# A change to a kernel

A Trainium2 kernel in Tile. Each change is traced through the code before it is run; then its result is given, and at the end why.

## The inputs

From the reference program:

~~~python
D_MODEL = 1024
BATCH = 1
SEQ = 1024
DEPTH = 1
CHUNK = 64
D_MIX = D_MODEL
GLA_W = D_MIX // 2
GLA_HEADS = 4
GLA_DV = GLA_W // GLA_HEADS
GLA_DK = GLA_DV // 2
GLA_QK_W = GLA_HEADS * GLA_DK
GLA_GATE_RANK = 16
GLA_GATE_TAU = 16.0
HGRN_W = D_MIX // 4
HGRN_HEADS = 4
HGRN_DV = HGRN_W // HGRN_HEADS
HGRN_DK = 64
HGRN_QK_W = HGRN_HEADS * HGRN_DK
SB_W = D_MIX - GLA_W - HGRN_W
SB_HEADS = 4
SB_DH = SB_W // SB_HEADS
SB_BLOCK = 128
IN_WIDTHS = (GLA_QK_W, GLA_QK_W, GLA_W, GLA_GATE_RANK, GLA_W,
             HGRN_QK_W, HGRN_QK_W, HGRN_W, HGRN_W,
             SB_W, SB_W, SB_W, SB_W)
D_IN = sum(IN_WIDTHS)
EPS = 1e-6
ATT_HEADS = 8
ATT_KV_HEADS = 2
ATT_HEAD_DIM = 64
ATT_GROUP = ATT_HEADS // ATT_KV_HEADS
WINDOW = 128
BLOCK = 128
ML_HEADS = 4
ML_HEAD_DIM = 128
ML_CHUNK = 64
CONV_WIDTH = 4
MEM_LEN = 256
X_HEADS = 4
X_HEAD_DIM = 128
N_GROUPS = 4
EXPERTS_PER_GROUP = 8
N_EXPERTS = N_GROUPS * EXPERTS_PER_GROUP
TOP_K = 2
D_EXPERT = 512
MOE_BLOCK = 128
def setup_inputs(seed=0):
    out = dict(first_inputs(seed))
    for name, value in second_inputs(seed + 1).items():
        if name != "x":
            out[name + "_2"] = value
    return out
def setup_inputs(seed=0):
    import zlib
    import numpy as np
    out = dict(_drawn_inputs(seed))
    spreads = {}
    factors = {'b_gla_gate': 3.055,
     'conv_b_2': 7.19,
     'norm_att_out_2': 3.36,
     'norm_ml_out_2': 3.345,
     'norm_cross_2': 8.0,
     'norm_mem_2': 8.0,
     'b_router_group_2': 30.904,
     'b_router_expert_2': 40.912,
     'norm_final_2': 7.913,
     'norm_ffn_2': 8.0}
    for name, (base, spread) in spreads.items():
        noise = np.random.default_rng([zlib.crc32(name.encode()), seed]).standard_normal(out[name].shape)
        drawn = base * np.exp(spread * noise) if base else spread * noise
        out[name] = __import__('jax').numpy.asarray(drawn.astype(out[name].dtype))
    for name, factor in factors.items():
        out[name] = (out[name] * factor).astype(out[name].dtype)
    return out
~~~

## The kernel

This version passes the check below. Parts that the changes do not touch are left out, as marked.

~~~python
import math
from contextlib import ExitStack
import concourse.bass as bass
import concourse.tile as tile
from concourse import mybir
from concourse._compat import with_exitstack
from concourse.masks import make_identity
F32 = mybir.dt.float32
F32R = mybir.dt.float32r
I32 = mybir.dt.int32
U8 = mybir.dt.uint8
BF16 = mybir.dt.bfloat16
AF = mybir.ActivationFunctionType
ALU = mybir.AluOpType
AX = mybir.AxisListType
PSUM = bass.MemoryType.PSUM
EPS = 1e-6
S = 1024
D = 1024
HALF = 512
LEVELS = (64, 32, 16, 8, 4, 2)
@with_exitstack
# ... lines 23 to 29 left out
):
    nc = tc.nc
    pe, act, dve, pool, sp = nc.tensor, nc.scalar, nc.vector, nc.gpsimd, nc.sync
    def A(o, i, f, **kw):
        act.activation(out=o, in_=i, func=f, **kw)
    def TT(o, a, b, op, eng=None):
        (eng or dve).tensor_tensor(out=o, in0=a, in1=b, op=op)
    def TS(o, a, s1, op0, s2=None, op1=None, eng=None):
        if op1 is None:
            (eng or dve).tensor_scalar(out=o, in0=a, scalar1=s1, scalar2=None, op0=op0)
        else:
            (eng or dve).tensor_scalar(out=o, in0=a, scalar1=s1, scalar2=s2, op0=op0, op1=op1)
    def STT(o, a, s, b, op0, op1, **kw):
        dve.scalar_tensor_tensor(out=o, in0=a, scalar=s, in1=b, op0=op0, op1=op1, **kw)
    def show(name, ap, view=lambda d: d):
        if dbg is not None and name in dbg:
            sp.dma_start(out=view(dbg[name]), in_=ap)
    MUL, ADD, SUB, MAX, MIN, POW, DIV = (
        ALU.mult, ALU.add, ALU.subtract, ALU.max, ALU.min, ALU.pow, ALU.divide)
    act.preload_act_table_set("natural_log_exp_and_others")
    def mkpool(name, stack=None, bufs=1, **kw):
        return (stack or ctx).enter_context(tc.tile_pool(name=name, bufs=bufs, reuse_waits="tile", **kw))
    const = mkpool("const")
    ps_stack = ExitStack()
    ps = [mkpool("ps", ps_stack, space=PSUM)]
    def bank(tag, bufs):
        return ps[0].tile([128, 512], F32, name=tag, tag=tag, bufs=bufs)
    def mmb():
        return bank("mm", 2)
    def tpb():
        return bank("tp", 2)
    def atb():
        return bank("tp", 2)
    def atb2():
        return ps[0].tile([128, 2, 512], F32, name="at2", tag="at2", bufs=2)
    ident = const.tile([128, 128], F32, name="ident")
    make_identity(nc, ident)
    cols = const.tile([128, 128], F32, name="cols")
    ncol = [0]
    def col(n):
        a = cols[:, ncol[0]:ncol[0] + n]
        ncol[0] += n
        return a
    def vec_cols(v, n):
        a = col(n)
        sp.dma_start(out=a, in_=v.rearrange("(k p) -> p k", p=128))
        return a
    st = mkpool("st")
    front = ExitStack()
    wp = mkpool("wp", front)
    big = mkpool("big", front)
    nx = mkpool("nx", front)
    def split(hi, lo, src, scale=None):
        if scale is None:
            A(hi, src, AF.Copy)
            TT(lo, src, hi.bitcast(F32), SUB)
        else:
            A(hi, src, AF.Identity, scale=scale)
            STT(lo, src, scale, hi.bitcast(F32), MUL, SUB)
    def slab(parts, k, n):
        raw = wp.tile([128, 1024], F32, name="raw", tag="raw", bufs=2)
        rv = raw[:, 0:k * n].rearrange("p (k n) -> p k n", k=k)
        o = 0
        for part in parts:
            w = part.shape[-1]
            sp.dma_start(out=rv[:, :, o:o + w], in_=part)
            o += w
        hi = wp.tile([128, 1024], F32R, name="whi", tag="whi", bufs=2)
        lo = wp.tile([128, 1024], F32R, name="wlo", tag="wlo", bufs=2)
        with tc.high_priority():
            split(hi[:, 0:k * n], lo[:, 0:k * n], raw[:, 0:k * n])
        return (hi[:, 0:k * n].rearrange("p (k n) -> p k n", k=k),
                lo[:, 0:k * n].rearrange("p (k n) -> p k n", k=k))
    def kview(w):
        return w.rearrange("(k p) n -> p k n", p=128)
    def mm3(o, l, r, start, stop):
        pe.matmul(out=o, lhsT=l[0], rhs=r[0], start=start, stop=False)
        pe.matmul(out=o, lhsT=l[0], rhs=r[1], start=False, stop=False)
        pe.matmul(out=o, lhsT=l[1], rhs=r[0], start=False, stop=stop)
    def fslice(n=HALF):
        t = big.tile([128, 2, HALF], F32R, name="fs", tag="fs", bufs=NB)
        return t[:, 0, 0:n], t[:, 1, 0:n]
    NB = 13
    def proj_fm(hT, parts, n=128, k=8):
        w = slab(parts, k, n)
        o = mmb()
        for i in range(k):
            mm3(o[0:n, 0:hT[i][0].shape[-1]], (w[0][:, i], w[1][:, i]), hT[i], i == 0, i == k - 1)
        return o
    def proj_tm(hT, w, c0, done, kk=8, n=256):
        nt = hT[0][0].shape[-1] // 128
        step = 4
        ws = [slab([kview(w)[:, k0:k0 + step, c0:c0 + n]], step, n) for k0 in range(0, kk, step)]
        for j in range(nt // 2):
# ... lines 124 to 130 left out
            done(j, o)
    def transpose4(o, srcs):
        for j, s in enumerate(srcs):
            pe.transpose(o[0:s.shape[-1], j * 128:j * 128 + s.shape[0]], s, ident[0:s.shape[0], 0:s.shape[0]])
    ones = const.tile([128, 1], F32, name="ones")
    pool.memset(ones, 1.0)
    mhalf = const.tile([128, 8], F32, name="mhalf")
    pool.memset(mhalf, -0.5)
    def rsq(o, ms, n):
        TS(o, ms, EPS, ADD, eng=pool)
        TT(o, o, mhalf[0:o.shape[0], 0:n], POW, eng=pool)
    def rstd_of(xt, n, junk):
        ss = st.tile([128, 1], F32, name="ss", tag="ss", bufs=4)
        A(junk, xt, AF.Square, scale=float(n) ** -0.5, accum_out=ss)
        r = st.tile([128, 1], F32, name="rstd", tag="rstd", bufs=4)
        rsq(r, ss, 1)
        return r
    def feat(srcs, scale=None, bias=None, n=HALF, kk=8):
        out_ = []
        for k in range(kk):
            o = tpb()
            transpose4(o, [s[:, k * 128:(k + 1) * 128] for s in srcs])
            src = o[:, 0:n]
            hi, lo = fslice(n)
            if bias is not None:
                t = st.tile([128, 512], F32, name="ft", tag="ft", bufs=2)
                TS(t[:, 0:n], src, scale[:, k:k + 1], MUL, bias[:, k:k + 1], ADD)
                split(hi, lo, t[:, 0:n])
            else:
                split(hi, lo, src, None if scale is None else scale[:, k:k + 1])
            out_.append((hi, lo))
        return out_
    def rows_of(h, t, n=1):
        return slice(h * HALF + t * 128, h * HALF + (t + n) * 128)
    def load_rows(src, h, n=4, tag="xt", bufs=4, p=None):
        xr = []
        for t in range(n):
            xt = (p or nx).tile([128, D], F32, name=tag, tag=tag, bufs=bufs)
            sp.dma_start(out=xt, in_=src[rows_of(h, t), :])
            xr.append(xt)
        return xr
    rms = const.tile([128, 2, 8], F32, name="rms")
    def resid_out(h, yT, w, kk, src, dst, kind, mul=None, pre=None):
        sq = st.tile([128, 4, 4], F32, name="sqs", tag="sqs", bufs=2)
        for n in range(4):
            cs_ = slice(n * 256, (n + 1) * 256)
            def done(j, b, n=n, cs_=cs_):
                xp = nx.tile([128, 2, 256], F32, name="xp", tag="xp", bufs=3)
                rs = rows_of(h, 2 * j, 2)
                sp.dma_start(out=xp, in_=src[rs, cs_].rearrange("(a p) n -> p a n", p=128))
                if pre is not None:
                    pre(xp, 2 * j, cs_)
                if mul is not None:
                    tmp = st.tile([128, 2, 256], F32, name="ot", tag="ft", bufs=2)
                    TT(tmp, b, mul[:, None, cs_].to_broadcast([128, 2, 256]), MUL)
                    TT(xp, xp, tmp, ADD)
                else:
                    TT(xp, b, xp, ADD)
                for a in range(2):
                    A(junk_tile()[:, 0:256], xp[:, a], AF.Square, scale=float(D) ** -0.5,
                      accum_out=sq[:, 2 * j + a, n:n + 1])
                pool.dma_start(out=dst[rs, cs_].rearrange("(a p) n -> p a n", p=128), in_=xp)
            proj_tm(yT, w, n * 256, done, kk=kk)
        r = rms[:, kind, 4 * h:4 * h + 4]
        dve.reduce_sum(out=r, in_=sq, axis=AX.X)
        rsq(r, r, 4)
    def junk_tile():
        return st.tile([128, 1024], BF16, name="junk", tag="junk", bufs=1)
    u_d = tc.dram_tile([S, D], F32)
    b1_stack = ExitStack()
    b1 = mkpool("b1", b1_stack)
    resetm = b1.tile([128, HALF], F32, name="resetm")
    pool.memset(resetm, 1.0)
    pool.memset(resetm[:, ::128], 0.0)
    lmask = b1.tile([128, 6, 256], U8, name="lmask")
    dmask = b1.tile([128, 128], U8, name="dmask")
    with tc.tile_pool(name="mk", bufs=1) as mk:
        si = mk.tile([128, 1], I32, name="si")
        ti = mk.tile([128, 256], I32, name="ti")
        s2 = mk.tile([128, 1], I32, name="s2")
        t2 = mk.tile([128, 256], I32, name="t2")
        sf = mk.tile([128, 2], F32, name="sf")
        tf = mk.tile([128, 256], F32, name="tf")
        pool.iota(si, pattern=[[0, 1]], base=0, channel_multiplier=1)
        pool.iota(ti, pattern=[[0, 4], [1, 64]], base=0, channel_multiplier=0)
        for l, sh in enumerate((5, 4, 3, 2, 1, 0)):
            TS(s2, si, sh, ALU.arith_shift_right)
            TS(t2, ti, sh, ALU.arith_shift_right, 1, ALU.arith_shift_left)
            dve.tensor_copy(out=sf[:, 0:1], in_=s2)
            dve.tensor_copy(out=tf, in_=t2)
            TS(lmask[:, l], tf, sf[:, 0:1], ALU.is_equal)
        dve.tensor_copy(out=dmask, in_=ident)
    cc = vec_cols(c[0], 8)
    cs = col(8)
    TS(cs, cc, -1.0, MUL, 40.0, MIN)
    A(cs, cs, AF.Exp)
    A(cs, cs, AF.Ln, bias=1.0)
    A(cs, cs, AF.Exp, scale=-1.0)
    TT(cs, cc, cs, MUL)
    bsh = vec_cols(b_ada[0, 0:1024], 8)
    bsc = vec_cols(b_ada[0, 1024:2048], 8)
    gcol = vec_cols(b_ada[0, 2048:3072], 8)
    shc, scc = col(8), col(8)
    gate = b1.tile([128, D], F32, name="gate")
    def ada_cols(c0, n):
        o = mmb()
        for k in range(8):
            for c1 in range(0, n, 8):
                raw = adp.tile([128, 1024], F32, name="wa", tag="wa", bufs=16)
                sp.dma_start(out=raw, in_=w_ada[0, k * 128:(k + 1) * 128, (c0 + c1) * 128:(c0 + c1 + 8) * 128])
                for j in range(8):
                    pe.matmul(out=o[:, c1 + j:c1 + j + 1], lhsT=raw[:, j * 128:(j + 1) * 128], rhs=cs[:, k:k + 1],
                              start=(k == 0 and c1 + j == 0), stop=(k == 7 and c1 + j == n - 1))
        return o
    wl_raw = b1.tile([128, 8, 16], F32, name="wl_raw")
    sp.dma_start(out=wl_raw, in_=kview(w_in[0])[:, :, 1024:1040])
    wl = b1.tile([128, 8, 32], F32R, name="wl")
    A(wl[:, :, 0:16], wl_raw, AF.Copy)
    TT(wl[:, :, 16:32], wl_raw, wl[:, :, 0:16].bitcast(F32), SUB)
    w2 = b1.tile([32, 256], F32, name="w2")
    sp.dma_start(out=w2[0:16], in_=w_gla_gate2[0])
    sp.dma_start(out=w2[16:32], in_=w_gla_gate2[0])
# ... lines 253 to 257 left out
    sp.dma_start(out=hnw[0:64], in_=hgrn_norm_w[0].rearrange("(p o) -> p o", o=1))
    sp.dma_start(out=hnw[64:128], in_=hgrn_norm_w[0].rearrange("(p o) -> p o", o=1))
# ... lines 260 to 270 left out
    def ada_gate():
        o = ada_cols(16, 8)
        TT(gcol, o[:, 0:8], gcol, ADD)
        for g in range(2):
            o = tpb()
            for j in range(4):
                dg = st.tile([128, 128], F32, name="dg", tag="ft", bufs=2)
                TS(dg, ident, gcol[:, 4 * g + j:4 * g + j + 1], MUL)
                pe.matmul(out=o[:, j * 128:(j + 1) * 128], lhsT=ones.to_broadcast([128, 128]), rhs=dg, start=True,
                          stop=True)
            dve.tensor_copy(out=gate[:, g * 512:(g + 1) * 512], in_=o)
    def h_first(h, xt):
        for x_ in xt:
            r = rstd_of(x_, D, junk_tile())
            TS(x_, x_, r, MUL)
        return feat(xt, scc, shc)
    x0 = load_rows(x[0], 0)
    ad_stack = ExitStack()
    adp = mkpool("adp", ad_stack)
    ap_ = ada_cols(0, 16)
    TT(shc, ap_[:, 0:8], bsh, ADD)
    STT(scc, ap_[:, 8:16], 1.0, bsc, ADD, ADD)
    hT0 = h_first(0, x0)
    ada_gate()
    ad_stack.close()
    a1_stack = ExitStack()
    a1 = mkpool("a1", a1_stack)
    stf = [a1.tile([128, 2, 4, 128], F32, name=f"stf{i}") for i in range(1)]
    for t in stf:
        pool.memset(t, 0.0)
    kc_full = a1.tile([128, 2, S], F32, name="kc_full")
    vc_full = a1.tile([128, 8, 256], F32, name="vc_full")
    states = {}
    n_pair = [0]
    def gla_pair(key, h, q, k, sp_, v, dv, cexp, write):
        full = stf[n_pair[0] % len(stf)]
        n_pair[0] += 1
        P = a1.tile([128, HALF], F32, name="P", tag="P", bufs=2)
        dve.tensor_tensor_scan(out=P, data0=resetm, data1=sp_, initial=0.0, op0=MUL, op1=ADD)
        P3 = P.rearrange("p (c t) -> p c t", t=128)
        for l, B in enumerate(LEVELS + (1,)):
            if l % 2 == 0:
                lp = atb2()
            lv = lp[:, :, 256 * (l % 2):256 * (l % 2) + 256]
            nb = HALF // (2 * B)
            qp = a1.tile([128, HALF // 2], F32, name="qp", tag="qp", bufs=2)
# ... lines 317 to 319 left out
            if B > 1:
                d = a1.tile([128, HALF], F32, name="d", tag="d", bufs=3)
# ... lines 322 to 324 left out
                E = a1.tile([128, HALF], F32, name="E", tag="E", bufs=3)
# ... lines 326 to 329 left out
                kp = a1.tile([128, HALF], F32, name="kp", tag="kp", bufs=3)
# ... lines 331 to 334 left out
            else:
                E = a1.tile([128, HALF], F32, name="E", tag="E", bufs=3)
# ... lines 337 to 339 left out
            m = 64 if B == 64 else 128
            for ch in range(4):
                for hh in range(2):
                    r = slice(64 * hh, 64 * hh + 64)
                    pe.matmul(out=lv[0:m, hh, ch * 64:ch * 64 + 64], lhsT=kp[r, ch * m:ch * m + m],
                              rhs=qp[r, ch * 64:ch * 64 + 64], start=True, stop=True)
            fv = full.rearrange("p h c t -> p h (c t)").rearrange("p h (n b) -> p h n b", b=2 * B)[:, :, :, B:]
            sv = lv.rearrange("p h (n b) -> p h n b", b=B)
            mv = lmask[:, max(l - 1, 0), None].rearrange("p h (n b) -> p h n b", b=B).to_broadcast([128, 2, 256 // B, B])
            if B == 64:
                A(fv[0:64], sv[0:64], AF.Copy)
            elif B == 1:
# ... lines 352 to 354 left out
        qk = a1.tile([128, HALF], F32, name="qk", tag="d", bufs=3)
        TT(qk, q, k, MUL)
        for ch in range(4):
            for hh in range(2):
                r = slice(64 * hh, 64 * hh + 64)
                pe.matmul(out=lp[:, hh, 256 + ch:257 + ch], lhsT=qk[r, ch * 128:ch * 128 + 128], rhs=ones[r],
                          start=True, stop=True)
        dve.copy_predicated(full, dmask[:, None, None].to_broadcast([128, 2, 4, 128]),
                            lp[:, :, 256:260, None].to_broadcast([128, 2, 4, 128]))
        d = a1.tile([128, HALF], F32, name="d", tag="d", bufs=3)
        TT(d.rearrange("p (c t) -> p c t", t=128), P3, P3[:, :, 127:128].to_broadcast([128, 4, 128]), SUB, eng=pool)
        kd = a1.tile([128, HALF], F32, name="kd", tag="kp", bufs=3)
        A(kd, d, AF.Exp, scale=cexp)
        TT(kd, k, kd, MUL)
        qs = a1.tile([128, HALF], F32, name="qs", tag="E", bufs=3)
        A(qs, P, AF.Exp, scale=-cexp)
        TT(qs, q, qs, MUL)
        dec = a1.tile([128, 4], F32, name="dec", tag="dec", bufs=2)
# ... lines 373 to 375 left out
        kt = a1.tile([128, 4, 128], F32, name="kt", tag="d", bufs=3)
        A(kt.rearrange("p c d -> p (c d)"), o, AF.Copy)
        up = atb().rearrange("p (c n) -> p c n", c=4)
        for ch in range(4):
# ... lines 380 to 382 left out
        before = []
        for ch in range(4):
            s0 = states.get(key)
            before.append(s0)
            if ch < 3:
                s1 = a1.tile([128, dv], F32, name="Si", tag="Si", bufs=6)
            else:
                s1 = a1.tile([128, dv], F32, name=f"S{key}", tag=f"S{key}", bufs=2)
# ... lines 391 to 395 left out
        ov = atb2()[:, :, 0:4 * dv].rearrange("p h (c n) -> p h c n", c=4)
        for ch in range(4):
# ... lines 398 to 404 left out
    def rms_gate(y, ov, f0, dv):
        for hh in range(2):
            sq = st.tile([128, 512], F32, name="sq", tag="ft", bufs=2)
            A(sq[:, 0:4 * dv], ov[:, hh].rearrange("p c n -> p (c n)"), AF.Square, scale=float(dv) ** -0.5)
            ss = st.tile([128, 4], F32, name="ss4", tag="ss4", bufs=4)
            dve.reduce_sum(out=ss, in_=sq[:, 0:4 * dv].rearrange("p (g n) -> p g n", n=dv), axis=AX.X)
            rsq(ss, ss, 4)
            for ch in range(4):
                yv = y[:, ch, f0 + hh * dv:f0 + (hh + 1) * dv]
                STT(yv, ov[:, hh, ch], ss[:, ch:ch + 1], yv, MUL, MUL)
    def silu(o, src):
        e = st.tile([128, 512], F32, name="sg", tag="ft", bufs=2)
        ev = e if len(src.shape) == 2 else e.rearrange("p (a n) -> p a n", a=src.shape[1])
        TS(ev, src, -1.0, MUL, 40.0, MIN)
        A(ev, ev, AF.Exp)
        A(ev, ev, AF.Ln, bias=1.0)
        A(ev, ev, AF.Exp, scale=-1.0)
        TT(o, src, ev, MUL)
    def first_mixer(h, hT):
        yT = [None] * 8
        win = kview(w_in[0])
        def fm(c0, consume):
            consume(proj_fm(hT, [win[:, :, c0:c0 + 128]]))
        def values(c0):
            v = a1.tile([128, 4, 256], F32, name="vv", tag="vv", bufs=2)
            proj_tm(hT, w_in[0], c0, lambda i, b: A(v[:, 2 * i:2 * i + 2], b, AF.Copy))
            return v
        def gates(c0):
            y = a1.tile([128, 4, 256], F32, name="yg", tag="yg", bufs=3)
            proj_tm(hT, w_in[0], c0, lambda i, b: silu(y[:, 2 * i:2 * i + 2], b))
            show(f"y{h}g", y)
            return y
        def slices(y, k0, norm):
            show(f"y{h}", y, lambda d_: d_.rearrange("(t p) f -> p t f", p=128)[:, :, k0 * 128:k0 * 128 + 256])
            for kk in range(2):
                o = tpb()
                transpose4(o, [y[:, t, kk * 128:(kk + 1) * 128] for t in range(4)])
                yT[k0 + kk] = fslice()
                split(*yT[k0 + kk], o, norm)
        qc = a1.tile([128, 2, HALF], F32, name="qc", tag="qc", bufs=1)
# ... lines 445 to 449 left out
        for t in range(4):
# ... lines 451 to 453 left out
            for pr in range(2):
                carry = [None, None]
                for s0 in range((n // 4) * 4, -1, -4):
# ... lines 457 to 463 left out
                    for hh in range(2):
                        z = a1.tile([128, HALF], F32, name="z", tag="kp", bufs=3)
                        e = a1.tile([128, HALF], F32, name="ze", tag="E", bufs=3)
# ... lines 467 to 472 left out
                        cu = a1.tile([128, HALF], F32, name="cu", tag="d", bufs=3)
# ... lines 474 to 479 left out
                        if s0:
                            cy = a1.tile([128, 1], F32, name="cy", tag="cy", bufs=4)
# ... lines 482 to 487 left out
                        pt = a1.tile([128, HALF], F32, name="pt", tag="pt", bufs=2)
# ... lines 489 to 501 left out
        lrs = a1.tile([32, HALF], F32, name="lrs", tag="E", bufs=3)
        A(lrs, lr[0:32], AF.Copy)
        sps = []
        for pr in range(2):
            g = tpb()
            pe.matmul(out=g, lhsT=w2[:, 128 * pr:128 * pr + 128], rhs=lrs, start=True, stop=True)
            e = a1.tile([128, HALF], F32, name="spe", tag="E", bufs=3)
            s_ = a1.tile([128, HALF], F32, name="sp", tag="sp", bufs=2)
# ... lines 510 to 514 left out
        for pr in range(2):
            q = a1.tile([128, HALF], F32, name="q", tag="q", bufs=2)
            k = a1.tile([128, HALF], F32, name="k", tag="k", bufs=2)
# ... lines 518 to 526 left out
        for pr in range(2):
            q = a1.tile([128, HALF], F32, name="q", tag="q", bufs=2)
            k = a1.tile([128, HALF], F32, name="k", tag="k", bufs=2)
            fm(1552 + 128 * pr, lambda b: silu(q, b))
            s_ = a1.tile([128, HALF], F32, name="sp", tag="sp", bufs=2)
            def forget(b, pr=pr):
                e = a1.tile([128, HALF], F32, name="spe", tag="E", bufs=3)
                d = a1.tile([128, HALF], F32, name="spx", tag="d", bufs=3)
                TS(e, b, -1.0, MUL, 40.0, MIN)
                A(e, e, AF.Exp)
                A(d, e, AF.Ln, scale=lb[:, pr:pr + 1], bias=1.0)
                A(e, e, AF.Ln, bias=1.0)
                STT(s_, b, -1.0, e, MUL, MAX)
                STT(k, b, -1.0, s_, MUL, SUB)
                A(k, k, AF.Exp, bias=lnoml[:, pr:pr + 1])
                TT(s_, s_, d, SUB)
            fm(1808 + 128 * pr, forget)
            gla_pair(f"b{pr}", h, q, k, s_, lambda ch, hh, pr=pr: ib[:, ch, (2 * pr + hh) * 64:(2 * pr + hh + 1) * 64],
# ... lines 545 to 547 left out
    for h in range(2):
        hT = hT0 if h == 0 else h_first(1, load_rows(x[0], 1))
        yT = first_mixer(h, hT)
        resid_out(h, yT, w_out[0], 8, x[0], u_d, 0, mul=gate)
    a1_stack.close()
# ... lines 553 to 557 left out
    fnw = a2.tile([128, D], F32, name="fnw")
    sp.dma_start(out=fnw, in_=final_norm_w.partition_broadcast(128))
    nmx = vec_cols(norm_mix_2[0], 8)
    nco = col(8)
    sp.dma_start(out=nco[:, 0:4], in_=norm_att_out_2[0].rearrange("(k p) -> p k", p=128))
    sp.dma_start(out=nco[:, 4:8], in_=norm_ml_out_2[0].rearrange("(k p) -> p k", p=128))
    ncr = vec_cols(norm_cross_2[0], 8)
    cvb = vec_cols(conv_b_2[0], 8)
    cvw = a2.tile([128, 4, 8], F32, name="cvw")
    for j in range(4):
        sp.dma_start(out=cvw[:, j], in_=conv_w_2[0, j].rearrange("(k p) -> p k", p=128))
    bgt = col(1)
    pool.memset(bgt, 0.0)
    sp.dma_start(out=bgt[0:4], in_=b_gates_2[0, 0:4].rearrange("(p o) -> p o", o=1))
    sp.dma_start(out=bgt[32:36], in_=b_gates_2[0, 4:8].rearrange("(p o) -> p o", o=1))
    sinks = col(8)
    sp.dma_start(out=sinks, in_=att_sinks_2[0].partition_broadcast(128))
    wg = a2.tile([128, 8, 64], F32R, name="wg")
    wgl = a2.tile([128, 8, 64], F32R, name="wgl")
    wg_raw = wp.tile([128, 1024], F32, name="raw", tag="raw", bufs=2)[:, 0:512].rearrange("p (k n) -> p k n", k=8)
    pool.memset(wg_raw, 0.0)
    sp.dma_start(out=wg_raw[:, :, 0:4], in_=kview(w_in_2[0])[:, :, 2816:2820])
    sp.dma_start(out=wg_raw[:, :, 32:36], in_=kview(w_in_2[0])[:, :, 2820:2824])
    split(wg, wgl, wg_raw)
    sel = a2.tile([4, 4, 128], F32, name="sel")
# ... lines 583 to 585 left out
    ndist = a2.tile([128, 256], F32, name="ndist")
    pool.iota(ndist, pattern=[[1, 256]], base=-128, channel_multiplier=-1, allow_small_or_imprecise_dtypes=True)
# ... lines 588 to 591 left out
    k_full = a2.tile([128, S], F32, name="k_full")
    v_full = a2.tile([128, 8, 128], F32, name="v_full")
    hist = a2.tile([128, 8, 3], F32, name="hist")
# ... lines 595 to 598 left out
    KS = float(128) ** -0.5
    lnks = col(1)
    pool.memset(lnks, -0.5 * math.log(128.0))
    def mix2_norm(h):
        xr = load_rows(u_d, h)
        for t, xt in enumerate(xr):
            STT(xt, xt, rms[:, 0, 4 * h + t:4 * h + t + 1], fnw, MUL, MUL)
            show("x1", xt, lambda d_: d_[rows_of(h, t), :])
            r = rstd_of(xt, D, junk_tile())
            TS(xt, xt, r, MUL)
        return feat(xr, nmx)
    def first_norm(h):
        def pre(xp, t, cs_):
            for a in range(2):
                STT(xp[:, a], xp[:, a], rms[:, 0, 4 * h + t + a:4 * h + t + a + 1], fnw[:, cs_], MUL, MUL)
        return pre
    pools = {}
    def mt(shape, name, tag, bufs, dt=F32):
        return pools["mix"].tile(shape, dt, name=name, tag=tag, bufs=bufs)
    def mlstm(h, hT, y):
# ... lines 619 to 631 left out
        A(e, e, AF.Ln, bias=1.0)
        TT(e, e, xf, MAX)
        B = mt([4, HALF], "Brow", "cr", 2)
# ... lines 635 to 641 left out
        for nm, r_ in (("B", B), ("A", Ar)):
            rowc[nm] = a2.tile([4, 1], F32, name="rc" + nm, tag="rc" + nm, bufs=2)
# ... lines 644 to 649 left out
        for ch in range(4):
# ... lines 651 to 660 left out
        def ogate(i, b, j):
            e_ = st.tile([128, 2, 256], F32, name="og1", tag="ft", bufs=2)
            TS(e_, b, -1.0, MUL, 40.0, MIN)
            A(e_, e_, AF.Exp)
            A(e_, e_, AF.Ln, bias=1.0)
            A(og[:, 2 * i:2 * i + 2, 256 * j:256 * j + 256], e_, AF.Exp, scale=-1.0)
        for j in range(2):
            proj_tm(hT, w_in_2[0], 2304 + 256 * j, lambda i, b, j=j: ogate(i, b, j))
        aend = a2.tile([128, 4, 5], F32, name="aend", tag="aend", bufs=2)
# ... lines 670 to 690 left out
        for hd in range(4):
# ... lines 692 to 726 left out
            for ch in range(4):
# ... lines 728 to 731 left out
                s1 = a2.tile([128, 129], F32, name=f"mS{hd}", tag="mS", bufs=8)
# ... lines 733 to 757 left out
            sq = st.tile([128, 4, 128], F32, name="sq", tag="ft", bufs=2)
            A(sq, y[:, :, hs], AF.Square, scale=float(128) ** -0.5)
            ss = st.tile([128, 4], F32, name="ss4", tag="ss4", bufs=4)
            dve.reduce_sum(out=ss, in_=sq, axis=AX.X)
            rsq(ss, ss, 4)
            TT(y[:, :, hs], y[:, :, hs], ss[:, :, None].to_broadcast([128, 4, 128]), MUL)
    def window(h, hT, y):
        win = kview(w_in_2[0])
        hs = slice(h * HALF, (h + 1) * HALF)
# ... lines 767 to 824 left out
    def y2_feat(y):
        out_ = []
        for k in range(8):
            o = tpb()
            transpose4(o, [y[:, t, k * 128:(k + 1) * 128] for t in range(4)])
            out_.append(fslice())
            split(*out_[-1], o, nco[:, k:k + 1])
        return out_
    nmm = vec_cols(norm_mem_2[0], 8)
    mem_kv = {}
    def memory():
        for nm, shape in (("kTh", [128, 4, 256]), ("kTl", [128, 4, 256]), ("cvh", [128, 2, 512]), ("cvl", [128, 2, 512])):
            mem_kv[nm] = xp_.tile(shape, F32R, name=nm)
        mt = load_rows(mem_2[0], 0, 2)
        for xt in mt:
# ... lines 840 to 849 left out
    def cross(h):
# ... lines 851 to 853 left out
        for t, xt in enumerate(xr):
            show("x2", xt, lambda d_: d_[rows_of(h, t), :])
            t_ = nx.tile([128, D], F32, name="xt", tag="xt", bufs=4)
            TS(t_, xt, rms[:, 1, 4 * h + t:4 * h + t + 1], MUL)
            xn.append(t_)
        hT = feat(xn, ncr)
        qh = xp_.tile([128, 4, HALF], F32R, name="cqh", tag="cqh", bufs=1)
        ql = xp_.tile([128, 4, HALF], F32R, name="cql", tag="cql", bufs=1)
        wv = kview(w_cq_2[0])
        for hd in range(4):
            b = proj_fm(hT, [wv[:, :, hd * 128:(hd + 1) * 128]])
            qs_ = xp_.tile([128, HALF], F32, name="cqs", tag="ca", bufs=2)
            A(qs_, b, AF.Copy, scale=KS)
            split(qh[:, hd], ql[:, hd], qs_)
        oh = xp_.tile([128, 4, HALF], F32R, name="coh", tag="coh", bufs=1)
        ol = xp_.tile([128, 4, HALF], F32R, name="col_", tag="col_", bufs=1)
        for hp in range(2):
            pth = xp_.tile([128, 2, 2, HALF], F32R, name="pth", tag="pth", bufs=1)
            ptl = xp_.tile([128, 2, 2, HALF], F32R, name="ptl", tag="ptl", bufs=1)
            for t in range(4):
# ... lines 874 to 879 left out
                mx = xp_.tile([128, 2], F32, name="cmx", tag="cmx", bufs=2)
                sm = xp_.tile([128, 2], F32, name="csm", tag="csm", bufs=2)
                dve.reduce_max(out=mx, in_=scv, axis=AX.X)
                TS(mx, mx, -1.0, MUL)
                p_ = xp_.tile([128, 2, 256], F32, name="cp", tag="cp", bufs=2)
# ... lines 885 to 902 left out
            def add(j, b):
                for t in range(2):
                    TT(xr[2 * j + t][:, cs_], b[:, t], xr[2 * j + t][:, cs_], ADD)
            proj_tm(oT, w_co_2[0], n * 256, add, kk=4)
        for t, xt in enumerate(xr):
# ... lines 908 to 910 left out
    lgt = const.tile([128, 8, 36], F32, name="lgt")
# ... lines 912 to 914 left out
    def router_weights():
        wr = xp_.tile([128, 8, 36], F32R, name="wr")
        wrl = xp_.tile([128, 8, 36], F32R, name="wrl")
        wr_raw = wp.tile([128, 1024], F32, name="raw", tag="raw", bufs=2)[:, 0:288].rearrange("p (k n) -> p k n", k=8)
        sp.dma_start(out=wr_raw[:, :, 0:4], in_=kview(w_router_group_2[0]))
        sp.dma_start(out=wr_raw[:, :, 4:36], in_=kview(w_router_expert_2[0]))
        split(wr, wrl, wr_raw)
        wr_["w"] = (wr, wrl)
        nff = xp_.tile([128, D], F32, name="nff")
        sp.dma_start(out=nff, in_=norm_ffn_2[0].partition_broadcast(128))
        wr_["n"] = nff
    brt = col(1)
    sp.dma_start(out=brt[0:4], in_=b_router_group_2[0].rearrange("(p o) -> p o", o=1))
    sp.dma_start(out=brt[4:36], in_=b_router_expert_2[0].rearrange("(p o) -> p o", o=1))
    def router(h, xr):
        wr, wrl = wr_["w"]
        nff = wr_["n"]
        for t, xt in enumerate(xr):
# ... lines 933 to 936 left out
        hT = feat(xr)
# ... lines 938 to 940 left out
        lr = xp_.tile([36, HALF], F32, name="lr", tag="ca", bufs=2)
# ... lines 942 to 947 left out
        hT = mix2_norm(h)
# ... lines 949 to 954 left out
        yT = y2_feat(y)
        mix_stack.close()
        resid_out(h, yT, w_out_2[0], 8, u_d, x2_d, 1, pre=first_norm(h))
# ... lines 958 to 967 left out
    ps[0] = mkpool("pse", space=PSUM)
    NE, C = 32, 128
    mo = mkpool("mo")
    idt = mo.tile([128, NE, 2], I32, name="idt")
    posk = mo.tile([128, 16], F32, name="posk")
    pk = mo.tile([128, 2, 8], F32, name="pk")
    rr = mo.tile([128, 16, 2 * NE], F32R, name="rr")
    tkr = mo.tile([128, 16, 2], F32R, name="tkr")
    islot = mo.tile([128, 128], F32, name="islot")
    pool.iota(islot, pattern=[[1, 128]], base=0, channel_multiplier=0, allow_small_or_imprecise_dtypes=True)
    rounds_t = mo.tile([128, 1], I32, name="rounds_t")
    x3t = []
    for t in range(8):
        xt = mo.tile([128, D], F32, name=f"x3t{t}")
        sp.dma_start(out=xt, in_=x3_d[t * 128:(t + 1) * 128, :])
        x3t.append(xt)
    def route():
        with tc.tile_pool(name="rt", bufs=1) as rt:
            def tl(shape, name, dt=F32):
                return rt.tile(shape, dt, name=name)
# ... lines 988 to 990 left out
            def first_max(v, n, name):
                m = tl([128, 8], "m" + name)
                dve.reduce_max(out=m, in_=v, axis=AX.X)
                oh = tl([128, 8, n], "o" + name)
                TT(oh, v, m[:, :, None].to_broadcast([128, 8, n]), ALU.is_equal)
                TT(oh, oh, prio[:, None, 0:n].to_broadcast([128, 8, n]), MUL)
                p = tl([128, 8], "p" + name)
                dve.reduce_max(out=p, in_=oh, axis=AX.X)
                TT(oh, oh, p[:, :, None].to_broadcast([128, 8, n]), ALU.is_equal)
                return m, oh
# ... lines 1001 to 1067 left out
    pos0 = mo.tile([128, 16], F32, name="pos0")
    NONE = 1048576.0
    def table(pos, rhs, n, out_i):
        o = bank("gu", 4)
        for j in range(16):
            m = ew.tile([128, 128], F32R, name="mt_", tag="mt_", bufs=2)
            TS(m, islot, pos[:, j:j + 1], ALU.is_equal)
            pe.matmul(out=o[:, 0:n], lhsT=m, rhs=rhs(j), start=(j == 0), stop=(j == 15))
        f = ew.tile([128, 64], F32, name="tf_", tag="tf_", bufs=1)
        TS(f[:, 0:n], o[:, 0:n], 0.0, ALU.is_equal, NONE, MUL)
        STT(f[:, 0:n], o[:, 0:n], -1.0, f[:, 0:n], ADD, ADD)
        dve.tensor_copy(out=out_i, in_=f[:, 0:n])
    def eload(src):
        raw = ew.tile([128, 2048], F32, name="eraw", tag="eraw", bufs=RAWB)
        sp.dma_start(out=raw.rearrange("p (k n) -> p k n", k=src.shape[1]), in_=src)
        return raw
    def esplit(raw, k, n):
        hi = ew.tile([128, 1024], F32R, name="ehi", tag="ehi", bufs=4)
        lo = ew.tile([128, 1024], F32R, name="elo", tag="elo", bufs=4)
        split(hi, lo, raw)
        return hi.rearrange("p (k n) -> p k n", k=k), lo.rearrange("p (k n) -> p k n", k=k)
    RAWB = 9
    def expert(wg_, wu_, wd_, itok, irow):
# ... lines 1091 to 1095 left out
        xh = ew.tile([128, 8, 128], F32R, name="xh", tag="xh", bufs=2)
        xl = ew.tile([128, 8, 128], F32R, name="xl", tag="xl", bufs=2)
# ... lines 1098 to 1112 left out
        hb = ew.tile([128, 512], F32, name="hb", tag="hb", bufs=2)
        A(hb, gu[0], AF.Silu)
        TT(hb, hb, gu[1], MUL)
        hh_ = ew.tile([128, 4, 128], F32R, name="hh", tag="hh", bufs=2)
        hl_ = ew.tile([128, 4, 128], F32R, name="hl", tag="hl", bufs=2)
# ... lines 1118 to 1120 left out
        yo = ps[0].tile([128, 2, 512], F32, name="yo", tag="yo", bufs=1)
# ... lines 1122 to 1128 left out
        ys = ew.tile([128, D], F32, name="ys", tag="ys", bufs=2)
# ... lines 1130 to 1135 left out
    xes = [ew.tile([128, D], F32, name=f"xe{i}") for i in range(2)]
# ... lines 1137 to 1142 left out
    shift = mo.tile([128, 1], F32, name="shift")
# ... lines 1144 to 1146 left out
    with tc.For_i(0, rounds) as r_:
        with tc.For_i(0, NE) as e_:
            pos = ew.tile([128, 16], F32, name="pos", tag="pos", bufs=1)
            TS(pos, posk, shift, SUB)
            ti = ew.tile([128, 2], I32, name="ti", tag="ti", bufs=1)
# ... lines 1152 to 1159 left out
    nfw = fin.tile([128, D], F32, name="nfw", tag="nfw", bufs=1)
    sp.dma_start(out=nfw, in_=norm_final_2.partition_broadcast(128))
    for t in range(8):
        rs = slice(t * 128, (t + 1) * 128)
        xt = x3t[t]
        yt = fin.tile([128, 2 * D], F32, name="fy", tag="fy", bufs=3)
        sp.dma_start(out=yt, in_=y_d.rearrange("(t k) d -> t (k d)", k=2)[rs, :])
# ... lines 1167 to 1170 left out
        sp.dma_start(out=out[0, rs, :], in_=xt)
_INS = ['x', 'c', 'w_ada', 'b_ada', 'w_in', 'w_gla_gate2', 'b_gla_gate', 'gla_norm_w', 'hgrn_lb_logits',
# ... lines 1173 to 1176 left out
_OUTS = [((1, 1024, 1024), 'float32')]
def kernel(**inputs):
# ... lines 1179 to 1185 left out
    for name in _INS:
        a = _np.ascontiguousarray(inputs[name])
        arrays[f"in_{name}_dram"] = a
        args.append(nc.dram_tensor(f"in_{name}_dram", a.shape, _mybir.dt.from_np(a.dtype), kind="ExternalInput").ap())
    for i, (shape, dtype) in enumerate(_OUTS):
        dt = _mybir.dt.from_np(_np.dtype(dtype))
        args.append(nc.dram_tensor(f"out_{i}_dram", shape, dt, kind="ExternalOutput").ap())
# ... lines 1193 to 1197 left out
~~~

## The check

Each version is built for the chip and then run in the instruction-level simulator with its race detector on. The run must end, and the outputs must be finite and agree with the reference within bounds. A version can fail by a data race, a semaphore race, a deadlock, NaN or inf, wrong values, a read of memory that it has not written, or a refusal by the build. The simulator fills memory that was never written with NaN and refuses most reads of bytes that still belong to an earlier tile. Tile gives a tile its slot at its first write; tiles of one tag take their slots in the order in which the code first writes them, while other ready work may be reordered; a deadlock over slots is found when the kernel is built.

## Change 1, to the kernel above

~~~diff
--- before.py
+++ after.py
@@ -109,7 +109,7 @@
     def fslice(n=HALF):
         t = big.tile([128, 2, HALF], F32R, name="fs", tag="fs", bufs=NB)
         return t[:, 0, 0:n], t[:, 1, 0:n]
-    NB = 13
+    NB, XPB = 12, 2
     def proj_fm(hT, parts, n=128, k=8):
         w = slab(parts, k, n)
         o = mmb()
@@ -145,9 +145,9 @@
         r = st.tile([128, 1], F32, name="rstd", tag="rstd", bufs=4)
         rsq(r, ss, 1)
         return r
-    def feat(srcs, scale=None, bias=None, n=HALF, kk=8):
+    def feat(srcs, scale=None, bias=None, n=HALF, ks=range(8)):
         out_ = []
-        for k in range(kk):
+        for k in ks:
             o = tpb()
             transpose4(o, [s[:, k * 128:(k + 1) * 128] for s in srcs])
             src = o[:, 0:n]
@@ -175,7 +175,7 @@
         for n in range(4):
             cs_ = slice(n * 256, (n + 1) * 256)
             def done(j, b, n=n, cs_=cs_):
-                xp = nx.tile([128, 2, 256], F32, name="xp", tag="xp", bufs=3)
+                xp = nx.tile([128, 2, 256], F32, name="xp", tag="xp", bufs=XPB)
                 rs = rows_of(h, 2 * j, 2)
                 sp.dma_start(out=xp, in_=src[rs, cs_].rearrange("(a p) n -> p a n", p=128))
                 if pre is not None:
@@ -202,24 +202,8 @@
     resetm = b1.tile([128, HALF], F32, name="resetm")
     pool.memset(resetm, 1.0)
     pool.memset(resetm[:, ::128], 0.0)
-    lmask = b1.tile([128, 6, 256], U8, name="lmask")
-    dmask = b1.tile([128, 128], U8, name="dmask")
-    with tc.tile_pool(name="mk", bufs=1) as mk:
-        si = mk.tile([128, 1], I32, name="si")
-        ti = mk.tile([128, 256], I32, name="ti")
-        s2 = mk.tile([128, 1], I32, name="s2")
-        t2 = mk.tile([128, 256], I32, name="t2")
-        sf = mk.tile([128, 2], F32, name="sf")
-        tf = mk.tile([128, 256], F32, name="tf")
-        pool.iota(si, pattern=[[0, 1]], base=0, channel_multiplier=1)
-        pool.iota(ti, pattern=[[0, 4], [1, 64]], base=0, channel_multiplier=0)
-        for l, sh in enumerate((5, 4, 3, 2, 1, 0)):
-            TS(s2, si, sh, ALU.arith_shift_right)
-            TS(t2, ti, sh, ALU.arith_shift_right, 1, ALU.arith_shift_left)
-            dve.tensor_copy(out=sf[:, 0:1], in_=s2)
-            dve.tensor_copy(out=tf, in_=t2)
-            TS(lmask[:, l], tf, sf[:, 0:1], ALU.is_equal)
-        dve.tensor_copy(out=dmask, in_=ident)
+    lmask = b1.tile([128, 6, 128], U8, name="lmask")
+    dmask = b1.tile([128, 64], U8, name="dmask")
     cc = vec_cols(c[0], 8)
     cs = col(8)
     TS(cs, cc, -1.0, MUL, 40.0, MIN)
@@ -229,20 +213,9 @@
     TT(cs, cc, cs, MUL)
     bsh = vec_cols(b_ada[0, 0:1024], 8)
     bsc = vec_cols(b_ada[0, 1024:2048], 8)
-    gcol = vec_cols(b_ada[0, 2048:3072], 8)
     shc, scc = col(8), col(8)
     gate = b1.tile([128, D], F32, name="gate")
-    def ada_cols(c0, n):
-        o = mmb()
-        for k in range(8):
-            for c1 in range(0, n, 8):
-                raw = adp.tile([128, 1024], F32, name="wa", tag="wa", bufs=16)
-                sp.dma_start(out=raw, in_=w_ada[0, k * 128:(k + 1) * 128, (c0 + c1) * 128:(c0 + c1 + 8) * 128])
-                for j in range(8):
-                    pe.matmul(out=o[:, c1 + j:c1 + j + 1], lhsT=raw[:, j * 128:(j + 1) * 128], rhs=cs[:, k:k + 1],
-                              start=(k == 0 and c1 + j == 0), stop=(k == 7 and c1 + j == n - 1))
-        return o
-    wl_raw = b1.tile([128, 8, 16], F32, name="wl_raw")
+    wl_raw = wp.tile([128, 1024], F32, name="raw", tag="raw", bufs=2)[:, 0:128].rearrange("p (k n) -> p k n", k=8)
     sp.dma_start(out=wl_raw, in_=kview(w_in[0])[:, :, 1024:1040])
     wl = b1.tile([128, 8, 32], F32R, name="wl")
     A(wl[:, :, 0:16], wl_raw, AF.Copy)
@@ -269,49 +242,84 @@
     TS(oml, lb, -1.0, MUL, 1.0, ADD)
     A(lnoml, oml, AF.Ln)
     def ada_gate():
-        o = ada_cols(16, 8)
-        TT(gcol, o[:, 0:8], gcol, ADD)
-        for g in range(2):
-            o = tpb()
-            for j in range(4):
-                dg = st.tile([128, 128], F32, name="dg", tag="ft", bufs=2)
-                TS(dg, ident, gcol[:, 4 * g + j:4 * g + j + 1], MUL)
-                pe.matmul(out=o[:, j * 128:(j + 1) * 128], lhsT=ones.to_broadcast([128, 128]), rhs=dg, start=True,
-                          stop=True)
-            dve.tensor_copy(out=gate[:, g * 512:(g + 1) * 512], in_=o)
-    def h_first(h, xt):
+        sp.dma_start(out=gate, in_=b_ada[0, 2048:3072].partition_broadcast(128))
+        for n in range(2):
+            o = mmb()
+            for k0 in range(0, 8, 2):
+                raw = wp.tile([128, 1024], F32, name="raw", tag="raw", bufs=2)
+                rv = raw.rearrange("p (k n) -> p k n", k=2)
+                sp.dma_start(out=rv, in_=kview(w_ada[0])[:, k0:k0 + 2, 2048 + n * 512:2048 + (n + 1) * 512])
+                for k in range(2):
+                    pe.matmul(out=o, lhsT=cs[:, k0 + k:k0 + k + 1].to_broadcast([128, 128]), rhs=rv[:, k],
+                              start=(k0 + k == 0), stop=(k0 + k == 7))
+            TT(gate[:, n * 512:(n + 1) * 512], o, gate[:, n * 512:(n + 1) * 512], ADD)
+    def h_first(h, xt, ks=range(8)):
         for x_ in xt:
             r = rstd_of(x_, D, junk_tile())
             TS(x_, x_, r, MUL)
-        return feat(xt, scc, shc)
-    x0 = load_rows(x[0], 0)
-    ad_stack = ExitStack()
-    adp = mkpool("adp", ad_stack)
-    ap_ = ada_cols(0, 16)
-    TT(shc, ap_[:, 0:8], bsh, ADD)
-    STT(scc, ap_[:, 8:16], 1.0, bsc, ADD, ADD)
-    hT0 = h_first(0, x0)
-    ada_gate()
-    ad_stack.close()
+        return feat(xt, scc, shc, ks=ks)
+    with ExitStack() as ad_stack:
+        adp = mkpool("adp", ad_stack)
+        row = adp.tile([1, 4, 512], F32, name="row")
+        orow = [atb2(), atb2()]
+        for k in range(8):
+            raw = adp.tile([128, 2048], F32, name="wa", tag="wa", bufs=8)
+            sp.dma_start(out=raw, in_=w_ada[0, k * 128:(k + 1) * 128, 0:2048])
+            if k == 2:
+                x0 = load_rows(x[0], 0)
+            for n in range(4):
+                pe.matmul(out=orow[n // 2][0:1, n % 2], lhsT=cs[:, k:k + 1], rhs=raw[:, n * 512:(n + 1) * 512],
+                          start=(k == 0), stop=(k == 7))
+        for i in range(2):
+            A(row[:, 2 * i:2 * i + 2], orow[i][0:1], AF.Copy)
+        o = tpb()
+        for j in range(16):
+            pe.matmul(out=o[:, j:j + 1], lhsT=row[:, j // 4, (j % 4) * 128:(j % 4) * 128 + 128], rhs=ones[0:1],
+                      start=True, stop=True)
+        TT(shc, o[:, 0:8], bsh, ADD)
+        STT(scc, o[:, 8:16], 1.0, bsc, ADD, ADD)
+        hT0 = h_first(0, x0)
+    with tc.tile_pool(name="mk", bufs=1) as mk:
+        si = mk.tile([128, 1], I32, name="si")
+        ti = mk.tile([128, 128], I32, name="ti")
+        s2 = mk.tile([128, 1], I32, name="s2")
+        t2 = mk.tile([128, 128], I32, name="t2")
+        sf = mk.tile([128, 2], F32, name="sf")
+        tf = mk.tile([128, 128], F32, name="tf")
+        pool.iota(si, pattern=[[0, 1]], base=0, channel_multiplier=1)
+        pool.iota(ti, pattern=[[0, 4], [1, 32]], base=0, channel_multiplier=0)
+        TS(si, si, 63, ALU.bitwise_and)
+        for l, sh in enumerate((5, 4, 3, 2, 1, 0)):
+            TS(s2, si, sh, ALU.arith_shift_right)
+            TS(t2, ti, sh, ALU.arith_shift_right, 1, ALU.arith_shift_left)
+            dve.tensor_copy(out=sf[:, 0:1], in_=s2)
+            dve.tensor_copy(out=tf, in_=t2)
+            TS(lmask[:, l], tf, sf[:, 0:1], ALU.is_equal)
+        TT(dmask, ident[:, 0:64], ident[:, 64:128], ADD)
     a1_stack = ExitStack()
     a1 = mkpool("a1", a1_stack)
-    stf = [a1.tile([128, 2, 4, 128], F32, name=f"stf{i}") for i in range(1)]
-    for t in stf:
+    stf = [a1.tile([128, 2, 4, 128], F32, name=f"stf{i}") for i in range(2)]
+    cmps = [a1.tile([128, 2, 4, 64], F32, name=f"cmp{i}") for i in range(2)]
+    for t in stf + cmps:
         pool.memset(t, 0.0)
+    hsel = a1.tile([128, 2], F32, name="hsel")
+    pool.memset(hsel, 0.0)
+    pool.memset(hsel[0:64, 0:1], 1.0)
+    pool.memset(hsel[64:128, 1:2], 1.0)
     kc_full = a1.tile([128, 2, S], F32, name="kc_full")
     vc_full = a1.tile([128, 8, 256], F32, name="vc_full")
     states = {}
     n_pair = [0]
     def gla_pair(key, h, q, k, sp_, v, dv, cexp, write):
-        full = stf[n_pair[0] % len(stf)]
+        full, cmp_ = stf[n_pair[0] % 2], cmps[n_pair[0] % 2]
         n_pair[0] += 1
         P = a1.tile([128, HALF], F32, name="P", tag="P", bufs=2)
         dve.tensor_tensor_scan(out=P, data0=resetm, data1=sp_, initial=0.0, op0=MUL, op1=ADD)
         P3 = P.rearrange("p (c t) -> p c t", t=128)
+        lpa, lpb = atb2(), atb2()
         for l, B in enumerate(LEVELS + (1,)):
-            if l % 2 == 0:
-                lp = atb2()
-            lv = lp[:, :, 256 * (l % 2):256 * (l % 2) + 256]
+            lv = lpa[:, :, 0:256] if l == 0 else (
+                lpa[:, :, 128 + 128 * l:256 + 128 * l] if l < 3 else lpb[:, :, 128 * (l - 3):128 * (l - 2)])
             nb = HALF // (2 * B)
             qp = a1.tile([128, HALF // 2], F32, name="qp", tag="qp", bufs=2)
             qpv = qp.rearrange("p (n b) -> p n b", b=B)
@@ -337,30 +345,37 @@
                 A(E[:, 0:HALF // 2], sp_[:, 1::2], AF.Exp, scale=-cexp)
                 TT(qp, q[:, 1::2], E[:, 0:HALF // 2], MUL)
                 kp = k
-            m = 64 if B == 64 else 128
             for ch in range(4):
-                for hh in range(2):
-                    r = slice(64 * hh, 64 * hh + 64)
-                    pe.matmul(out=lv[0:m, hh, ch * 64:ch * 64 + 64], lhsT=kp[r, ch * m:ch * m + m],
-                              rhs=qp[r, ch * 64:ch * 64 + 64], start=True, stop=True)
-            fv = full.rearrange("p h c t -> p h (c t)").rearrange("p h (n b) -> p h n b", b=2 * B)[:, :, :, B:]
+                for i in range(2):
+                    for hh in range(2):
+                        r = slice(64 * hh, 64 * hh + 64)
+                        o = ch * 128 + 64 * i
+                        if B == 64:
+                            if i == 0:
+                                pe.matmul(out=lv[0:64, hh, ch * 64:ch * 64 + 64], lhsT=kp[r, ch * 64:ch * 64 + 64],
+                                          rhs=qp[r, ch * 64:ch * 64 + 64], start=True, stop=True)
+                        else:
+                            pe.matmul(out=lv[64 * i:64 * i + 64, hh, ch * 32:ch * 32 + 32], lhsT=kp[r, o:o + 64],
+                                      rhs=qp[r, o // 2:o // 2 + 32], start=True, stop=True)
+            if B == 64:
+                A(full[0:64, :, :, 64:128], lv[0:64].rearrange("p h (c t) -> p h c t", c=4), AF.Copy)
+                continue
+            fv = cmp_.rearrange("p h c t -> p h (c t)").rearrange("p h (n b) -> p h n b", b=2 * B)[:, :, :, B:]
             sv = lv.rearrange("p h (n b) -> p h n b", b=B)
-            mv = lmask[:, max(l - 1, 0), None].rearrange("p h (n b) -> p h n b", b=B).to_broadcast([128, 2, 256 // B, B])
-            if B == 64:
-                A(fv[0:64], sv[0:64], AF.Copy)
-            elif B == 1:
+            mv = lmask[:, l - 1, None].rearrange("p h (n b) -> p h n b", b=B).to_broadcast([128, 2, 128 // B, B])
+            if B == 1:
                 dve.copy_predicated(fv[:, :, :, 0], mv[:, :, :, 0], sv[:, :, :, 0])
             else:
                 dve.copy_predicated(fv, mv, sv)
         qk = a1.tile([128, HALF], F32, name="qk", tag="d", bufs=3)
         TT(qk, q, k, MUL)
+        dg = tpb()[:, 0:8].rearrange("p (c h) -> p c h", h=2)
         for ch in range(4):
-            for hh in range(2):
-                r = slice(64 * hh, 64 * hh + 64)
-                pe.matmul(out=lp[:, hh, 256 + ch:257 + ch], lhsT=qk[r, ch * 128:ch * 128 + 128], rhs=ones[r],
-                          start=True, stop=True)
-        dve.copy_predicated(full, dmask[:, None, None].to_broadcast([128, 2, 4, 128]),
-                            lp[:, :, 256:260, None].to_broadcast([128, 2, 4, 128]))
+            pe.matmul(out=dg[:, ch], lhsT=qk[:, ch * 128:ch * 128 + 128], rhs=hsel, start=True, stop=True)
+        dve.copy_predicated(cmp_, dmask[:, None, None].to_broadcast([128, 2, 4, 64]),
+                            dg.rearrange("p c h -> p h c")[:, :, :, None].to_broadcast([128, 2, 4, 64]))
+        pool.tensor_copy(out=full[0:64, :, :, 0:64], in_=cmp_[0:64])
+        A(full[64:128, :, :, 64:128], cmp_[64:128], AF.Copy)
         d = a1.tile([128, HALF], F32, name="d", tag="d", bufs=3)
         TT(d.rearrange("p (c t) -> p c t", t=128), P3, P3[:, :, 127:128].to_broadcast([128, 4, 128]), SUB, eng=pool)
         kd = a1.tile([128, HALF], F32, name="kd", tag="kp", bufs=3)
@@ -403,15 +418,17 @@
                     pe.matmul(out=ov[:, hh, ch], lhsT=qs[r, ch * 128:(ch + 1) * 128], rhs=s0[r], start=False, stop=True)
         write(ov)
     def rms_gate(y, ov, f0, dv):
+        ss = st.tile([128, 8], F32, name="ss8", tag="ss4", bufs=4)
         for hh in range(2):
             sq = st.tile([128, 512], F32, name="sq", tag="ft", bufs=2)
             A(sq[:, 0:4 * dv], ov[:, hh].rearrange("p c n -> p (c n)"), AF.Square, scale=float(dv) ** -0.5)
-            ss = st.tile([128, 4], F32, name="ss4", tag="ss4", bufs=4)
-            dve.reduce_sum(out=ss, in_=sq[:, 0:4 * dv].rearrange("p (g n) -> p g n", n=dv), axis=AX.X)
-            rsq(ss, ss, 4)
+            dve.reduce_sum(out=ss[:, 4 * hh:4 * hh + 4], in_=sq[:, 0:4 * dv].rearrange("p (g n) -> p g n", n=dv),
+                           axis=AX.X)
+        rsq(ss, ss, 8)
+        for hh in range(2):
             for ch in range(4):
                 yv = y[:, ch, f0 + hh * dv:f0 + (hh + 1) * dv]
-                STT(yv, ov[:, hh, ch], ss[:, ch:ch + 1], yv, MUL, MUL)
+                STT(yv, ov[:, hh, ch], ss[:, 4 * hh + ch:4 * hh + ch + 1], yv, MUL, MUL)
     def silu(o, src):
         e = st.tile([128, 512], F32, name="sg", tag="ft", bufs=2)
         ev = e if len(src.shape) == 2 else e.rearrange("p (a n) -> p a n", a=src.shape[1])
@@ -420,7 +437,7 @@
         A(ev, ev, AF.Ln, bias=1.0)
         A(ev, ev, AF.Exp, scale=-1.0)
         TT(o, src, ev, MUL)
-    def first_mixer(h, hT):
+    def first_mixer(h, hT, ahead):
         yT = [None] * 8
         win = kview(w_in[0])
         def fm(c0, consume):
@@ -524,6 +541,7 @@
             slices(y, 2 * pr, gnw)
         ib = values(2064)
         y = gates(2320)
+        hg = []
         for pr in range(2):
             q = a1.tile([128, HALF], F32, name="q", tag="q", bufs=2)
             k = a1.tile([128, HALF], F32, name="k", tag="k", bufs=2)
@@ -541,14 +559,26 @@
                 A(k, k, AF.Exp, bias=lnoml[:, pr:pr + 1])
                 TT(s_, s_, d, SUB)
             fm(1808 + 128 * pr, forget)
+            hg.append((q, k, s_))
+        ahead()
+        for pr in range(2):
+            q, k, s_ = hg[pr]
             gla_pair(f"b{pr}", h, q, k, s_, lambda ch, hh, pr=pr: ib[:, ch, (2 * pr + hh) * 64:(2 * pr + hh + 1) * 64],
                      64, 1.0, lambda ov, pr=pr: rms_gate(y, ov, 128 * pr, 64))
         slices(y, 4, hnw)
         return yT
+    hTs = [hT0, None]
+    second = []
+    def second_half():
+        second.extend(load_rows(x[0], 1))
+        hTs[1] = h_first(1, second, ks=range(4))
     for h in range(2):
-        hT = hT0 if h == 0 else h_first(1, load_rows(x[0], 1))
-        yT = first_mixer(h, hT)
+        yT = first_mixer(h, hTs[h], second_half if h == 0 else lambda: None)
+        if h == 0:
+            ada_gate()
         resid_out(h, yT, w_out[0], 8, x[0], u_d, 0, mul=gate)
+        if h == 0:
+            hTs[1] += feat(second, scc, shc, ks=range(4, 8))
     a1_stack.close()
     b1_stack.close()
     x2_d = tc.dram_tile([S, D], F32)
~~~

### Trace

**Step 1. Hunks in order.**
- `NB, XPB = 12, 2`: tag fs goes 13→12, tag xp goes 3→2.
- `feat` takes `ks` in place of `kk`.
- `lmask` becomes [128,6,128] and `dmask` [128,64]. Their writes move below the adp block.
- `gcol` and `ada_cols` go. `wl_raw` moves to tag raw.
- `ada_gate` is rewritten over mm banks and raw. `h_first` gets `ks`.
- The adp block uses `row`, two at2 tiles and wa bufs=8.
- a1 has two `stf`, two `cmps` and `hsel`.
- `gla_pair` uses `lpa`, `lpb`, 64x64 matmuls and a tp bank for the diagonal.
- `rms_gate` shares one [128,8] statistic.
- HGRN projections for both pairs precede both `gla_pair` calls, with `ahead()` between. The second half's features are made in two groups of four.

**Step 2. Slots of fs.** Half 0 writes hT0 (8), then the yT slices: 6 and 7 (their call is in left-out lines), 0, 1, 2, 3. Slots 1-12 hold hT0 and four slices, so yT[2] and yT[3] need hT0 slots. The last hT0 reader is `fm(1808 + 128 * pr, forget)` at pr=1, later in code. Is this a cycle? The blocked instructions are the two splits, whose sources occupy both tp banks. `proj_fm` takes `mmb()` and slab tiles, not tp or fs. The q slot for HGRN pair 1 needs only the GLA pair 1 reads, which come before the blocked slices. By this count the passing code at 13 already needed 14, so one split already had to be overtaken by ready projections. The bank line of `proj_tm` is left out; `values` and `gates` rest on it. In the printed lines no cycle appears.

**Step 3. `ahead` and fs.** After the projections hT0 is free. yT[2], yT[3] and hTs[1][0..3] take six of its slots, and yT[4], yT[5] take the last two: 8 + 4 = 12, exactly NB. The feats for k=4..7 follow `resid_out`, whose `proj_tm` frees the yT slots. The xt tag has 4 slots. `second` fills them after x0's last transpose and is read until the second feat. `resid_out` uses xp, not xt, so this closes.

**Step 4. HGRN tiles kept in `hg`.** q, k and sp have bufs=2, and two of each live together. The `forget` closure runs inside `fm`, before k and s_ are rebound. `q, k, s_ = hg[pr]` restores the names before each `gla_pair`. Transient e and d in tags E and d are finished per call. Closed.

**Step 5. Conditioning row.** `orow[n // 2][0:1, n % 2]` is [1,512], one 2 KiB bank per n, so four groups sit in four banks. start at k=0 clears only its own bank. The Trainium skill's PSUM page warns about two open groups in one bank; here none share. ACT copies [1,2,512] to `row`. Then column j is `row[:, j // 4, (j % 4)*128...]`: j=0 gives columns 0-127, j=7 gives 896-1023, j=15 gives 1920-2047. Each is K=1 against `ones[0:1]`, written by `pool.memset(ones, 1.0)`. These single start/stop matmuls in one bank accumulate nothing. shc takes 0:8 and scc takes 8:16, as before.

**Step 6. Gate.** `cs[:, k].to_broadcast([128, 128])` as stationary gives every output row sum over p of cs[p]·w[p,n]. rv is [128,2,512], start at k0+k=0, stop at 7. The bias arrives by partition broadcast, then the add. The call precedes `resid_out(0)`. `gcol` has no remaining printed reader. `wl_raw` is DMA-written before both reads.

**Step 7. Masks.** si & 63 gives the row within its 64-block, and ti is 0..31 four times. For B=32, sh=5, the test is s>>5 == 0, so rows 0-31 pair with odd block 1. For B=1, s == 2j, column 2j+1. Each pair s<t within 64 is covered by the level of its top differing bit. `dmask` is the sum of two identity halves: 1 where p mod 64 = j. Both inputs start at partition 0. Masks are written before the first `gla_pair`.

**Step 8. Level matmuls.** lv is lpa[0:256], lpa[256:384], lpa[384:512], then lpb 0,128,256,384, all inside a 512-column bank. For ch=3, i=1: o=448, kp[448:512], qp[224:256], output rows 64:128, columns 96:128. Correct. Could row tiles collide? Row tile 64·hh always writes bank hh, and i changes only the column tile, so two row tiles never meet in a bank; the `hh` index in `out=lv[...]` closes it. fv at B=32 is [128,2,4,32], matching mv and sv. At B=1 it is 128 elements on each side.

**Step 9. Reassembly.** dg[:, ch] is [128,2]; hsel picks partitions 0-63 and 64-127, which is one head each. Level 0 writes full[0:64,…,64:128], Pool writes the upper-left block from SBUF to SBUF, and ACT writes the lower-right. The lower-left stays zero from memset. cmp_'s lower triangle is never touched, and its upper triangle and diagonal are rewritten every pair, so no stale value survives. The third at2 tile, `ov`, waits for lpa, whose readers all precede it.

**Step 10. `rms_gate`.** ss halves 0:4 and 4:8 are both written before `rsq(ss, ss, 8)`; mhalf is 8 wide. `4 * hh + ch` matches.

**Step 11. Space in the a1 phase.** Growth: stf 4096, cmps 4096, hsel 32 (padded from 8), ss4 0 (its 16-byte tile already took a padded 32-byte slot) = 8224. Savings: fs 4096, xp 2048, lmask 768, dmask 64, wl_raw 512 = 7488. Net +736 bytes. Printed tiles:
- wp 24576, fs 49152, nx 20480, st about 6450, const about 2276, b1 9024: 111958.
- a1: stf and cmps 12288, kc and vc 16384, P 4096, qp 2048, d/E/kp 18432, Si 3072, S tags 3072, vv 8192, yg 12288, qc 4096, pt 4096, q/k 8192, sp 4096: 100352, plus about 100 small.

The sum is near 212400 against about 212992 (208 KiB). Left-out lines may hold tiles, so the total cannot be settled here; this stays open. The adp phase is 111958 + 65536 + 8192 = 185686, which fits.

**Step 12. Other `feat` callers.** The printed ones pass no kk. The call in `memory` is left out. Later phases hold 8 fs tiles at a time in printed lines.

**Step 13. Weighing.** No printed line yields a race, wrong value or unwritten read. The riskiest new access is cmp_ reused across pairs, closed by the full upper-triangle cover plus the initial memset. What remains is a tight space budget, whose offsets (NB, XPB, masks, wl_raw) nearly cancel the growth, and the two blocked splits on tp. The forecast is a pass, with a build refusal as the main alternative.

Verdict before the run: it passes the check (chance of passing: 77 in 100).

### Result

The version passed the check.

## Why change 1 passed

A near version deadlocked:

~~~text
DeadlockException: Deadlock detected!
Tile xp_3571 (needed by I-3572, InstDMACopy from kernel.py::180) is waiting for a slot of tag 'xp' (without tag= or offset=, a tile's tag is its name) of pool 'nx' (bufs=2); all of that tag's slots are held by xp_3441, xp_3500.
Tile fs_2813 (needed by I-2816, InstActivation from kernel.py::34) is waiting for a slot of tag 'fs' (without tag= or offset=, a tile's tag is its name) of pool 'big' (bufs=12); all of that tag's slots are held by fs_1134, fs_1142, fs_1736, fs_1744, fs_2303, fs_2311, fs_2753, fs_2763, fs_2773, fs_2783, fs_2793, fs_2803.
[cut]
~~~

From that version to this one:

~~~diff
--- before.py
+++ after.py
@@ -146,7 +146,7 @@
         rsq(r, ss, 1)
         return r
-    def feat(srcs, scale=None, bias=None, n=HALF, kk=8):
+    def feat(srcs, scale=None, bias=None, n=HALF, ks=range(8)):
         out_ = []
-        for k in range(kk):
+        for k in ks:
             o = tpb()
             transpose4(o, [s[:, k * 128:(k + 1) * 128] for s in srcs])
@@ -254,9 +254,9 @@
                               start=(k0 + k == 0), stop=(k0 + k == 7))
             TT(gate[:, n * 512:(n + 1) * 512], o, gate[:, n * 512:(n + 1) * 512], ADD)
-    def h_first(h, xt):
+    def h_first(h, xt, ks=range(8)):
         for x_ in xt:
             r = rstd_of(x_, D, junk_tile())
             TS(x_, x_, r, MUL)
-        return feat(xt, scc, shc)
+        return feat(xt, scc, shc, ks=ks)
     with ExitStack() as ad_stack:
         adp = mkpool("adp", ad_stack)
@@ -569,6 +569,8 @@
         return yT
     hTs = [hT0, None]
+    second = []
     def second_half():
-        hTs[1] = h_first(1, load_rows(x[0], 1))
+        second.extend(load_rows(x[0], 1))
+        hTs[1] = h_first(1, second, ks=range(4))
     for h in range(2):
         yT = first_mixer(h, hTs[h], second_half if h == 0 else lambda: None)
@@ -576,4 +578,6 @@
             ada_gate()
         resid_out(h, yT, w_out[0], 8, x[0], u_d, 0, mul=gate)
+        if h == 0:
+            hTs[1] += feat(second, scc, shc, ks=range(4, 8))
     a1_stack.close()
     b1_stack.close()
~~~

The tightest place is tag `fs` (12 slots) around `ahead()` in half 0. By then yT[0..3], [6] and [7] hold six slots; [6] and [7] come from left-out lines. `ks=range(4)` adds four, and `slices(y, 4, hnw)` adds the last two: 6 + 4 + 2 = 12. Then `resid_out` can read all eight yT slices and free them, and `feat(second, scc, shc, ks=range(4, 8))` first writes the remaining four only after it.

The near version called `h_first(1, load_rows(x[0], 1))` with all eight. Its message lists twelve holders of `fs`: by their numbering, likely six yT slices (fs_1134 to fs_2311) and six features (fs_2753 to fs_2803). fs_2813, likely the seventh feature, waits. yT[4] and yT[5] come later in the tag's order, so they cannot take slots first. `resid_out` needs them, and only it frees the yT slots: a cycle. The `xp` wait is likely a consequence: xp_3441 and xp_3500 await additions of projections that cannot finish.

The rule is the stated one: tiles of a tag are first written in code order, and a slot is taken at first write. It comes from the check's description. The count comes from the code, and the message confirms that a cycle was found at build.

On a chip. No chip run of this version is shown, and a pass in the simulator leaves that open.

The trace in hindsight. The forecast was right. Step 3 decided it: "8 + 4 = 12, exactly NB" recounts correctly, and it places features 4..7 after `resid_out`. It did not ask what eight early features would do, which is 6 + 8 + 2 = 16 against 12. Step 13 ranked `cmp_` as the riskiest access, although the near run shows the `fs` order to be the narrow place.

The pass settles Step 2's doubt about the two blocked slices and Step 11's open space total. Step 11's sums recount to 111958, 100352 and 185686. Steps 2, 11 and 12 leaned on left-out lines: the order of yT[6] and yT[7], `proj_tm`'s bank, unseen tiles, and the call in `memory`.

To carry over. When work for a later phase is moved ahead of the last tiles that the current phase must write in the same tag, add the tiles still held, the early ones and those still to come against bufs. If the sum exceeds bufs, check that the reader which frees them needs nothing queued behind the early ones.
